# A change to a kernel

A Trainium2 kernel in raw Bass. Each change is traced through the code before it is run; then its result is given, and at the end why.

## The inputs

From the reference program:

~~~python
D_MODEL = 1024
BATCH = 1
SEQ = 256
DEPTH = 1
MEM_LEN = 256
DA_HEADS = 4
DA_HEAD_DIM = 64
DA_V_DIM = 2 * DA_HEAD_DIM
DA_QK_WIDTH = DA_HEADS * 2 * DA_HEAD_DIM
DA_WIDTH = DA_HEADS * DA_V_DIM
RW_HEADS = 4
RW_HEAD_DIM = 64
RW_WIDTH = RW_HEADS * RW_HEAD_DIM
RW_DECAY_LORA = 64
RW_AAA_LORA = 64
RW_GATE_LORA = 128
RW_COLS = 3 * RW_WIDTH + RW_DECAY_LORA + RW_AAA_LORA + RW_GATE_LORA
MEM_HEADS = 4
MEM_HEAD_DIM = 64
MEM_WIDTH = MEM_HEADS * MEM_HEAD_DIM
D_MIX = DA_WIDTH + RW_WIDTH + MEM_WIDTH
D_IN = 2 * DA_QK_WIDTH + DA_WIDTH + RW_COLS + MEM_WIDTH
Q_BLOCK = 128
N_GROUPS = 4
EXPERTS_PER_GROUP = 4
N_EXPERTS = N_GROUPS * EXPERTS_PER_GROUP
TOP_K_IN_GROUP = 2
D_EXPERT = 512
RMS_EPS = 1e-6
RW_GN_EPS = 64e-5
MASK_VALUE = -1e30
DEPTH_2 = 2
HEAD_DIM = 64
N_HEADS = D_MODEL // HEAD_DIM
A_HEADS = N_HEADS // 2
A_BRANCHES = ((128, 1), (512, 4), (2048, 16))
B_HEADS = N_HEADS - A_HEADS
B_Q_RANK = D_MODEL // 4
IDX_HEADS = 8
IDX_DIM = 32
TOPK_MAX = 256
def setup_inputs(seed=0):
    out = dict(first_inputs(seed))
    for name, value in second_inputs(seed + 1).items():
        if name != "x":
            out[name + "_2"] = value
    return out
def setup_inputs(seed=0):
    import zlib
    import numpy as np
    out = dict(_drawn_inputs(seed))
    spreads = {}
    factors = {'da_lambda_q2': 2.722,
     'da_lambda_k2': 22.514,
     'rw_w2': 22.561,
     'rw_k_k': 23.313,
     'rw_k_a': 3.92,
     'rw_gn_w': 18.435,
     'rw_gn_b': 29.231,
     'mem_norm': 7.357,
     'mem_q_norm': 7.652,
     'mem_k_norm': 8.0,
     'b_group_router': 15.965,
     'b_expert_router': 30.75,
     'final_g_2': 23.823,
     'hyb_cq_g_2': 49.007,
     'swa_sinks_2': 11.321,
     'da_q_norm': 8.0,
     'da_k_norm': 5.717,
     'da_lambda_q1': 46.376,
     'da_lambda_k1': 64.0,
     'da_subln': 6.274,
     'ffn_norm': 6.031,
     'norm_g_2': 2.695,
     'rel_bias_table_2': 3.867}
    for name, (base, spread) in spreads.items():
        noise = np.random.default_rng([zlib.crc32(name.encode()), seed]).standard_normal(out[name].shape)
        drawn = base * np.exp(spread * noise) if base else spread * noise
        out[name] = jnp.asarray(drawn.astype(out[name].dtype))
    for name, factor in factors.items():
        out[name] = (out[name] * factor).astype(out[name].dtype)
    return out
~~~

## The kernel

This version passes the check below. Parts that the changes do not touch are left out, as marked.

~~~python
from contextlib import ExitStack
import numpy as np
import concourse.bass as bass
from concourse import mybir
F32 = mybir.dt.float32
F32R = mybir.dt.float32r
I32 = mybir.dt.int32
ALU = mybir.AluOpType
ACT = mybir.ActivationFunctionType
AX = mybir.AxisListType
P = 128
S = 256
T = S // P
D = 1024
# ... lines 15 to 19 left out
BIG = 1e30
GONE = -3e38
D_FF, D_EXPERT, N_EXPERTS = 2816, 512, 16
FF_TILES = D_FF // P
EXPERT_TILES = D_EXPERT // P
MOE_TILES = N_EXPERTS * EXPERT_TILES
N_RW, N_QKV, N_MEM, N_OUT, N_HYB, N_SWA = 3, 5, 2, 3, 8, 4
RW0 = 0
QKV0 = RW0 + N_RW
MEM0 = QKV0 + N_QKV
OUT0 = MEM0 + N_MEM
MOE0 = OUT0 + N_OUT
FFA0 = MOE0 + MOE_TILES
HYB0 = FFA0 + FF_TILES
HOUT0 = HYB0 + N_HYB
FFB0 = HOUT0 + N_OUT
FFC0 = FFB0 + FF_TILES
SWA0 = FFC0 + FF_TILES
SOUT0 = SWA0 + N_SWA
# ... lines 39 to 54 left out
LEVELS = (1, 2, 4, 8, 16, 32, 64)
CONSTS = {}
for _name, _n in (("ident", 128), ("lower_t", 128), ("strict_t", 128), ("level1", 128), ("level_t", 128 * len(LEVELS)),
                  ("causal", 512), ("blockones", 128), ("ones", 128), ("headsel", 8), ("desc16", 32), ("desc4", 8)):
    CONSTS[_name] = sum(n for _, n in CONSTS.values()), _n
CONSTW = sum(n for _, n in CONSTS.values())
DA_SLOPES = [2.0 ** (-8.0 * (h + 1) / 4) for h in range(4)]
# ... lines 62 to 67 stand in the diff
    ctx = ExitStack()
    with ctx:
# ... lines 70 to 72 left out
        def S_(name):
            if name not in sems:
                sems[name] = ctx.enter_context(nc.semaphore(name))
            return sems[name]
# ... lines 77 to 83 left out
        x_res = sb("x_res", [P, T, D])
# ... lines 85 to 87 left out
        const = sb("const", [P, CONSTW])
        posi = sb("posi", [P, S + T], I32)
        stat = sb("stat", [P, 256])
        arena_kb = 78
        arena = sb("arena", [P, arena_kb * 256])
        ps = ctx.enter_context(nc.psum_tensor("ps", [P, 8, 512], F32))
# ... lines 94 to 113 left out
        ident = cst("ident")
        taken = [0]
        def stats(n):
            o = taken[0]
            taken[0] += n
            assert taken[0] <= 256
            return stat[:, o:o + n]
        ssq = stats(2)
        std = stats(2)
        rstd = stats(2)
        nmax = stats(8).rearrange("p (r m) -> p r m", m=2)
        nsink = stats(8).rearrange("p (r m) -> p r m", m=2)
        esink = stats(8).rearrange("p (r m) -> p r m", m=2)
        den = stats(8).rearrange("p (r m) -> p r m", m=2)
        rden = stats(4).rearrange("p (r m) -> p r m", m=2)
        nlam1 = stats(1)
        lamp = stats(2)
        lame = stats(2)
        nlam = stats(1)
        qgain = stats(1)
        mqgain = stats(1)
        mixgain = stats(8)
# ... lines 136 to 141 left out
        m8 = stats(8)
# ... lines 143 to 160 left out
        inv, invt, prod = (at(32 + 4 * i, 8, P) for i in range(3))
        levt = [at(44 + 4 * i, 8, P) for i in range(2)]
# ... lines 163 to 196 left out
        sc, scw, smask = at(13, T, S), at(15, S), at(64, T, S)
# ... lines 198 to 222 left out
        for i in range(N_SWA):
            projections[SWA0 + i] = flat[3 * i:3 * i + 3]
        proj_order = sorted(projections)
# ... lines 226 to 232 stand in the diff
            places, col = [], [at_n, at_n]
            k = 0
            for j, it in enumerate(tiles):
# ... lines 236 to 264 left out
        ATT1, ATT2, ATT3, ATT4 = (0, 12), (12, 20), (20, 28), (28, 44)
# ... lines 266 to 279 left out
        ffs = [(MOE0, MOE_TILES, 0), (FFA0, FF_TILES, MOE_TILES), (FFB0, FF_TILES, MOE_TILES + FF_TILES),
# ... lines 281 to 283 left out
        def ff_loop(eng, tile, tiles):
# ... lines 285 to 290 left out
            tile(tiles - 2)
            tile(tiles - 1)
        block = ctx.enter_context(nc.Block())
        @block.sync
# ... lines 295 to 300 stand in the diff
                for j in range(2):
                    sp.wait_ge(S_("hi_d"), 2 * i + (j + 1))
                    sp.wait_ge(S_("lo_d"), 2 * i + (j + 1))
                    sp.dma_start(raw[:, j, :], wstream[bass.ds(2 * i + (j + 2), 1)].rearrange("o p n -> (o p) n")
                                 ).then_inc(S_(f"raw_full{j}"), 16)
            for n in range(2 + (N_SLOTS - 2) // 2 * 2, N_SLOTS):
                sp.wait_ge(S_("hi_d"), n - 1)
                sp.wait_ge(S_("lo_d"), n - 1)
                load(n, n % 2)
            for t in range(T):
                sp.wait_ge(S_("final"), t + 1)
                sp.dma_start(out[t * P:(t + 1) * P, :], scaled[:, t, :]).then_inc(S_("out_written"), 16)
            sp.wait_ge(S_("out_written"), 16 * T)
        @block.gpsimd
        def _(pool):
# ... lines 316 to 327 left out
            pool.wait_ge(S_("l1t_ready"), 2)
# ... lines 329 to 341 stand in the diff
            for u in range(*ATT3):
                un = units[u]
                w = un["nk"] * P
# ... lines 345 to 353 left out
        def _(act):
            step = [0]
            def link(ins):
                step[0] += 1
                ins.then_inc(S_("act_step"), 1)
                act.wait_ge(S_("act_step"), step[0])
            def split_hi(n, part_, i=None, per=0):
# ... lines 361 to 365 left out
                nc.scalar.activation(w_hi[:, slot, lo:hi], raw[:, slot, lo:hi], ACT.Copy).then_inc(
                    S_(f"hi_{part_}"), 1)
            def proj(n, evacuate=True):
                if n + 1 < N_SLOTS:
                    split_hi(n + 1, "gu")
                    split_hi(n + 1, "d")
                if not evacuate:
                    return
                act.wait_ge(S_("d_used"), n + 1)
                pair, n_first, places = psum_places(n)
                last = None
                groups = []
                for j, it, views in places:
                    if it[0] == "T":
                        groups.append((it[1], views[0]))
                    elif it[0] == "W":
                        groups += [(it[1][:, t, :], views[t][:, 0:8]) for t in range(T)]
                    else:
                        groups += [(it[1][:, t, it[2]:it[2] + P], views[t]) for t in range(T)]
                for dst, src in groups:
                    last = nc.scalar.activation(dst, src, ACT.Copy)
# ... lines 387 to 398 stand in the diff
                    nc.scalar.activation(std, ssq, ACT.Sqrt, bias=RMS_EPS, scale=1.0 / D).then_inc(S_("std_ready"), 1)
                for q in range(4):
                    act.wait_ge(S_("tr_ready"), 4 * c + q + 1)
                    for k in (2 * q, 2 * q + 1):
                        ins = nc.scalar.activation(xT_hi[:, k, :], ps[:, 4 + q, S * (k % 2):S * (k % 2) + S],
                                                   ACT.Copy, scale=n["gain"][:, k:k + 1])
                    ins.then_inc(S_("xt_hi"), 1)
            def exp_unit(u):
                un = units[u]
                w = un["nk"] * P
                act.wait_ge(S_("att_max"), u + 1)
                for m in range(2):
                    ins = nc.scalar.activation(se[:, u % 4, m, 0:w], se[:, u % 4, m, 0:w], ACT.Exp,
                                               bias=nmax[:, u % 4, m:m + 1], accum_out=den[:, u % 4, m:m + 1])
                if un["kind"] == "c":
                    ins = nc.scalar.activation(esink[:, u % 4], nsink[:, u % 4], ACT.Exp)
                ins.then_inc(S_("att_exp"), 1)
            def evac_unit(u):
                un = units[u]
                nb = un["nk"] * (1 if un["kind"] == "da" else 2)
# ... lines 419 to 421 left out
                nc.scalar.activation(pt[:, u % 2, 0:nb].rearrange("p b t -> p (b t)"), ps[:, 4 + u % 2, 0:nb * P],
                                     ACT.Copy).then_inc(S_("att_pt"), 1)
            def attention(u0, u1):
                for i in range(u0, u1 + 3):
                    if i < u1:
                        exp_unit(i)
                    if u0 <= i - 2 < u1:
                        evac_unit(i - 2)
            def feed_forward(n0, tiles, f0):
                def tile(f, i=None, per=0):
                    n = n0 + f
                    if n + 1 < N_SLOTS:
                        split_hi(n + 1, "gu", i, per)
                    act.wait_ge(S_("gu_used"), plus(n + 1, i, per))
                    if f0 + f >= 2:
                        act.wait_ge(S_("h_ready"), plus(f0 + f - 1, i, per))
                    nc.scalar.activation(silu[:, f % 2, :], ps[:, 4 + f % 2, 0:S], ACT.Silu).then_inc(
                        S_("silu_ready"), 1)
# ... lines 440 to 455 stand in the diff
                                 ps[0:16, 1:3, :].rearrange("p v j -> p (v j)"), ACT.Copy).then_inc(S_("vec_ready"), 1)
            for n in range(RW0, QKV0):
                proj(n)
# ... lines 459 to 464 left out
            for j in range(2):
                ins = nc.scalar.activation(two["a"][:, j, :], ps[:, 1, S * j:S * j + S], ACT.Sigmoid,
                                           bias=pc("a0")[:, j:j + 1])
# ... lines 468 to 470 left out
            nc.scalar.activation(g_tok.rearrange("p t s -> p (t s)"), ps[:, 2, :], ACT.Copy).then_inc(S_("g_ready"), 1)
            act.wait_ge(S_("rw_cum"), 1)
            for j in range(2):
                for c in range(T):
                    w = slice(P * c, P * c + P)
                    q = 2 * j + c
                    nc.scalar.activation(two["e1"][:, j, w], two["cum"][:, j, w], ACT.Exp, scale=-KAPPA,
                                         bias=mid[:, q:q + 1])
                    nc.scalar.activation(two["e2"][:, j, w], two["cum"][:, j, w], ACT.Exp, scale=KAPPA,
                                         bias=nmid[:, q:q + 1])
                    nc.scalar.activation(two["e0"][:, j, w], two["cumx"][:, j, w], ACT.Exp, scale=-KAPPA,
                                         bias=mid[:, q:q + 1])
            nc.scalar.activation(fac, fac, ACT.Exp, scale=-KAPPA).then_inc(S_("rw_exp"), 1)
# ... lines 484 to 487 left out
            nc.scalar.activation(rk_sum.rearrange("p t h -> p (t h)"), ps[:, 6, 0:8], ACT.Copy).then_inc(S_("tok_ready"), 1)
            for c in range(T):
                act.wait_ge(S_("rw_gram"), c + 1)
                for i in range(2):
                    ins = nc.scalar.activation(
                        l1t[:, 4 * c + i:4 * c + 4:2, :],
# ... lines 494 to 504 stand in the diff
            act.wait_ge(S_("rw_y"), 1)
            for n in range(QKV0, MEM0):
                proj(n)
# ... lines 508 to 511 left out
            nc.scalar.activation(hss, hss, ACT.Sqrt, bias=RMS_EPS, scale=1.0 / HD).then_inc(S_("head_std"), 1)
# ... lines 513 to 519 left out
            nc.scalar.activation(mkT.rearrange("p j s -> p (j s)"), ps[:, 1, :], ACT.Copy, scale=pc("mem_k")).then_inc(
# ... lines 521 to 523 left out
            nc.scalar.activation(hss[:, 0:8], hss[:, 0:8], ACT.Sqrt, bias=RMS_EPS, scale=1.0 / P).then_inc(
# ... lines 525 to 531 left out
            nc.scalar.activation(rt_e21, rt_d21, ACT.Exp).then_inc(S_("route_exp"), 1)
            for b in range(8):
                act.wait_ge(S_("gate_psum"), b + 1)
                nc.scalar.activation(gate_b[:, 2 * b:2 * b + 2, :].rearrange("p e s -> p (e s)"), ps[:, b % 2, :],
                                     ACT.Copy).then_inc(S_("gate_ready"), 1)
# ... lines 537 to 543 stand in the diff
            nc.scalar.activation(hss[:, 0:2], hss[:, 0:2], ACT.Sqrt, bias=RMS_EPS, scale=1.0 / S).then_inc(
# ... lines 545 to 551 left out
            nc.scalar.activation(qiT.rearrange("p j s -> p (j s)"), ps[:, 7, :], ACT.Copy).then_inc(S_("qb_ready"), 1)
# ... lines 553 to 558 left out
            attention(*ATT2)
            attention(*ATT3)
            norm(6)
            for n in range(HOUT0, FFB0):
# ... lines 563 to 571 stand in the diff
            norm(10)
            for n in range(SOUT0, FFD0):
# ... lines 574 to 580 stand in the diff
            link(ins)
            nc.scalar.activation(std, ssq, ACT.Sqrt, bias=RMS_EPS, scale=1.0 / D).then_inc(S_("std_ready"), 1)
        @block.vector
        def _(dve):
            step = [0]
            tt, ts, stt = nc.vector.tensor_tensor, nc.vector.tensor_scalar, nc.vector.scalar_tensor_tensor
            def link(ins):
                step[0] += 1
                ins.then_inc(S_("dve_step"), 1)
                dve.wait_ge(S_("dve_step"), step[0])
# ... lines 591 to 596 left out
            def proj(n, residual=False):
                if n + 1 < N_SLOTS:
                    split_lo(n + 1, "gu")
                    split_lo(n + 1, "d")
                if residual:
                    dve.wait_ge(S_("d_used"), n + 1)
                    pair, n_first, places = psum_places(n)
                    w = len(places) * P
                    c = places[0][1][2]
                    for t in range(T):
                        ins = tt(x_res[:, t, c:c + w], ps[:, pair + t, 0:w], x_res[:, t, c:c + w], ALU.add)
                    ins.then_inc(S_("evacuated"), 1)
            def norm(c):
                n = norms[c]
                if n["norm"]:
                    dve.wait_ge(S_("std_ready"), normed[c] + 1)
                    link(nc.vector.reciprocal(rstd, std))
                    for t in range(T):
                        ins = ts(scaled[:, t, :], n["src"][:, t, :], rstd[:, t:t + 1], None, ALU.mult)
                    ins.then_inc(S_("xs_ready"), 1)
                for q in range(4):
                    dve.wait_ge(S_("xt_hi"), 4 * c + q + 1)
                    for k in (2 * q, 2 * q + 1):
                        ins = stt(xT_lo[:, k, :], ps[:, 4 + q, S * (k % 2):S * (k % 2) + S], n["gain"][:, k:k + 1],
                                  xT_hi[:, k, :].bitcast(F32), ALU.mult, ALU.subtract)
                    ins.then_inc(S_("xt_lo"), 1)
            def max_unit(u):
                un = units[u]
# ... lines 625 to 628 left out
                dst, src = se[:, r, :, 0:w], ps[:, 2 * (u % 2):2 * (u % 2) + 2, 0:w]
# ... lines 630 to 642 left out
                if un["kind"] == "c":
                    link(ins)
                    ins = tt(nsink[:, r], pr("sinks")[:, 2 * un["j"]:2 * un["j"] + 2], nmax[:, r], ALU.add)
                ins.then_inc(S_("att_max"), 1)
            def combine_unit(u):
                w, r = units[u]["nk"] * P, u % 4
                dve.wait_ge(S_("att_exp"), u + 1)
                link(nc.vector.reciprocal(rden[:, u % 2], den[:, r]))
                link(tt(nlam1, rden[:, u % 2, 1:2], nlam, ALU.mult))
                link(ts(se[:, r, 0, 0:w], se[:, r, 0, 0:w], rden[:, u % 2, 0:1], None, ALU.mult))
                stt(se[:, r, 0, 0:w], se[:, r, 1, 0:w], nlam1, se[:, r, 0, 0:w], ALU.mult, ALU.add).then_inc(
                    S_("att_comb"), 1)
            def out_unit(u):
                un = units[u]
                r, t = u % 4, un["t"]
                dve.wait_ge(S_("att_pv"), u + 1)
                if un["kind"] == "da":
                    nc.vector.tensor_copy(mixed[:, t, P * un["h"]:P * un["h"] + P], ps[:, 6 + u % 2, 0:P]).then_inc(
                        S_("att_out"), 1)
                    return
                if un["kind"] == "c":
                    link(tt(den[:, r], den[:, r], esink[:, r], ALU.add))
                link(nc.vector.reciprocal(rden[:, u % 2], den[:, r]))
# ... lines 666 to 679 stand in the diff
                    n, b = n0 + f, f % 2
                    if n + 1 < N_SLOTS:
                        split_lo(n + 1, "gu", i, per)
                    dve.wait_ge(S_("silu_ready"), plus(f0 + f + 1, i, per))
                    if f >= 2:
                        dve.wait_ge(S_("d_used"), plus(n - 1, i, per))
                    if gated:
                        e = f // EXPERT_TILES
                        g = gate_b[:, e, :] if i is None else gate_b[:, bass.ds(i + e, 1), :].rearrange(
                            "p o s -> p (o s)")
                        tt(silu[:, b, :], silu[:, b, :], g, ALU.mult).then_inc(S_("h_gated"), 1)
                        dve.wait_ge(S_("h_gated"), plus(f + 1, i, per))
                    up = ps[:, 4 + b, S:2 * S]
                    tt(h_hi[:, b, :], up, silu[:, b, :], ALU.mult)
                    tt(h32[:, b, :], up, silu[:, b, :], ALU.mult).then_inc(S_("h_full"), 1)
                    dve.wait_ge(S_("h_full"), plus(f0 + f + 1, i, per))
                    tt(h_lo[:, b, :], h32[:, b, :], h_hi[:, b, :].bitcast(F32), ALU.subtract).then_inc(S_("h_ready"), 1)
# ... lines 697 to 708 stand in the diff
            nc.vector.memset(mixgain[:, 4:8], 1.0)
            nc.vector.memset(onegain, 1.0)
# ... lines 711 to 719 stand in the diff
            for n in range(RW0, QKV0):
                proj(n)
            dve.wait_ge(S_("evacuated"), evac_until(QKV0 - 1))
            tt(rw_d[:, :, 1:S], rw_c[:, :, 0:S - 1], rw_c[:, :, 1:S], ALU.subtract)
# ... lines 724 to 769 left out
            for c in range(T):
                dve.wait_ge(S_("rw_gram"), c + 1)
                for a_bank, i in ((2, 0), (2, 1), (0, 0), (0, 1)):
# ... lines 773 to 775 left out
                    def masked(dst, bank, a, mask):
                        src = ps[:, bank, :].rearrange("p (j a t) -> p j a t", j=2, a=2)[:, :, a, :]
# ... lines 778 to 787 left out
            eye8 = ident.unsqueeze(1).broadcast_to([P, 8, P])
# ... lines 789 to 807 stand in the diff
                    ins = nc.vector.tensor_copy(rhs_sb[:, i:4:2, :], ps[:, i, 0:2 * HD].rearrange("p (j e) -> p j e", j=2))
                ins.then_inc(S_("rhs_ready"), 1)
                dve.wait_ge(S_("rw_u"), c + 1)
                ts(u_sb, ps[:, 2, 0:4 * HD].rearrange("p (h e) -> p h e", h=4), -1.0, None, ALU.mult).then_inc(
# ... lines 812 to 832 left out
            nc.vector.tensor_reduce(v2_, y2, AX.X, ALU.add).then_inc(S_("rw_var"), 1)
# ... lines 834 to 857 left out
            dve.wait_ge(S_("evacuated"), evac_until(OUT0 - 1))
# ... lines 859 to 920 left out
            tt(rt_d21, rt_m2, rt_m1, ALU.subtract).then_inc(S_("route_top"), 1)
# ... lines 922 to 930 left out
            tt(rt_gate, rt_h1, rt_h2, ALU.add).then_inc(S_("gates"), 1)
# ... lines 932 to 938 left out
            dve.wait_ge(S_("evacuated"), evac_until(HOUT0 - 1))
            link(tt(cqsq, cq, cq, ALU.mult))
            nc.vector.tensor_reduce(hss[:, 0:2], cqsq, AX.X, ALU.add).then_inc(S_("cq_ss"), 1)
# ... lines 942 to 947 left out
            for t in range(T):
                w = P * (t + 1)
                s_ = sc[:, t, 0:w]
                dve.wait_ge(S_("relu_ready"), t + 1)
                link(ts(s_, relu[:, 0, 0, 0:w], widx[:, t, 0:1], None, ALU.mult))
                for h in range(1, 8):
                    ins = stt(s_, relu[:, h % 4, h // 4, 0:w], widx[:, t, h:h + 1], s_, ALU.mult, ALU.add)
                    if h < 7:
                        link(ins)
# ... lines 957 to 970 stand in the diff
                proj(n, residual=True)
            norm(7)
            feed_forward(*ffs[2], 2)
# ... lines 974 to 987 left out
            for t in range(T):
                stt(scaled[:, t, :], x_res[:, t, :], rstd[:, t:t + 1], pr("final_g"), ALU.mult, ALU.mult).then_inc(
                    S_("final"), 1)
        @block.tensor
        def _(pe):
            mm = nc.tensor.matmul
# ... lines 994 to 1000 left out
            def norm(c, wait=None):
                n = norms[c]
                if n["norm"]:
                    pe.wait_ge(S_("xs_ready"), normed[c] + 1)
                if wait:
                    pe.wait_ge(S_(wait[0]), wait[1])
                src = scaled if n["norm"] else n["src"]
                for q in range(4):
                    for k in (2 * q, 2 * q + 1):
                        for t in range(T):
# ... lines 1011 to 1018 stand in the diff
                if q >= 2:
                    pe.wait_ge(S_("evacuated"), q - 1)
                pair, n_first, places = psum_places(n)
                s = n % 2
                wv = [w[:, s, :].rearrange("p (k c) -> p k c", k=KD) for w in (w_hi, w_lo)]
                jobs = []
                if n_first:
                    c0, w = n_first[0] * P, len(n_first) * P
                    for t in range(T):
                        jobs.append([(ps[:, pair + t, 0:w], [x[:, k, P * t:P * t + P] for x in (xT_hi, xT_lo)],
                                      [v[:, k, c0:c0 + w] for v in wv]) for k in range(KD)])
                for j, it, views in places:
# ... lines 1031 to 1038 stand in the diff
            def scores_unit(u):
                un = units[u]
                w, t = un["nk"] * P, un["t"]
# ... lines 1042 to 1048 left out
            def trans_unit(u):
                un = units[u]
# ... lines 1051 to 1059 left out
            def pv_unit(u):
                un = units[u]
# ... lines 1062 to 1073 left out
            def attention(u0, u1):
                for i in range(u0, u1 + 3):
                    if i < u1:
                        scores_unit(i)
                    if u0 <= i - 2 < u1:
# ... lines 1079 to 1085 stand in the diff
                    pe.wait_ge(S_("h_ready"), plus(f0 + f + 1, i, per))
                    pe.wait_ge(S_("hi_d"), plus(n + 1, i, per))
                    pe.wait_ge(S_("lo_d"), plus(n + 1, i, per))
                    for t in range(T):
                        for half in range(2):
# ... lines 1091 to 1096 stand in the diff
                    s = n % 2
                    pe.wait_ge(S_("hi_gu"), plus(n + 1, i, per))
                    pe.wait_ge(S_("lo_gu"), plus(n + 1, i, per))
                    if f >= 2:
# ... lines 1101 to 1106 stand in the diff
                    last.then_inc(S_("gu_used"), 1)
                    if f:
# ... lines 1109 to 1114 stand in the diff
            pe.wait_ge(S_("tab_loaded"), 32)
# ... lines 1116 to 1124 stand in the diff
            for j in range(2):
                mm(ps[:, 0, S * j:S * j + S], sw("w2a2")[0:64, P * j:P * j + P], rw_tanh[0:64, :], start=True, stop=True)
            for j in range(2):
                mm(ps[:, 1, S * j:S * j + S], sw("w2a2")[64:128, P * j:P * j + P], rw_x[64:128, 6, :], start=True, stop=True)
# ... lines 1129 to 1136 left out
            pe.wait_ge(S_("evacuated"), evac_until(QKV0 - 1))
# ... lines 1138 to 1150 left out
            for c in range(T):
# ... lines 1152 to 1155 left out
                for j in range(2):
                    for i in range(2):
                        o = slice(HD * i, HD * i + HD)
                        ar = rw_ar[o, j, c].rearrange("p a t -> p (a t)")
                        mm(ps[:, i, S * j:S * j + S], rw_b[o, j, w], ar, start=True, stop=True)
                        mm(ps[:, 2 + i, S * j:S * j + S], rw_k[o, j, w], ar, start=True, stop=True)
                        ins = mm(ps[:, 4 + i, P * j:P * j + P], rw_ar[o, j, c, 0, :], rw_b[o, j, w], start=True, stop=True)
                ins.then_inc(S_("rw_gram"), 1)
# ... lines 1164 to 1181 stand in the diff
                for h in range(4):
                    j, i = h // 2, h % 2
                    o = slice(HD * i, HD * i + HD)
# ... lines 1185 to 1213 left out
            pe.wait_ge(S_("rw_y"), 1)
            for n in range(QKV0, MEM0):
# ... lines 1216 to 1222 stand in the diff
                for h in range(4):
                    for t in range(T):
# ... lines 1225 to 1233 left out
            ins.then_inc(S_("qk_tr"), 1)
            pe.wait_ge(S_("qk_ready"), 2)
# ... lines 1236 to 1243 stand in the diff
                    for x in (xT_hi, xT_lo):
                        ins = mm(ps[:, t, 0:20], x[:, k, P * t:P * t + P].bitcast(F32), rw[:, k, :],
                                 start=k == 0 and x is xT_hi, stop=k == KD - 1 and x is xT_lo)
            ins.then_inc(S_("route_psum"), 1)
            pe.wait_ge(S_("gates"), 1)
            for b in range(8):
                if b >= 2:
                    pe.wait_ge(S_("gate_ready"), b - 1)
                for e in (2 * b, 2 * b + 1):
                    for t in range(T):
                        o = S * (e % 2) + P * t
                        ins = mm(ps[:, b % 2, o:o + P], rt_gate[:, t, e:e + 1].broadcast_to([P, P]), ident, start=True,
# ... lines 1256 to 1267 stand in the diff
                for t in range(T):
                    ins = flip(ps[:, 4, S * k + P * t:S * k + P * t + P], cq[:, t, P * k:P * k + P])
# ... lines 1270 to 1278 left out
            for t in range(T):
                if t:
                    pe.wait_ge(S_("relu_ready"), t)
                for j in range(2):
                    for i in range(4):
                        o = slice(32 * i, 32 * i + 32)
                        ins = mm(ps[:, i, S * j:S * j + S], qiT[o, j, P * t:P * t + P], kiT[o, :], start=True, stop=True)
                ins.then_inc(S_("idx_psum"), 1)
            pe.wait_ge(S_("relu_ready"), T)
            attention(*ATT2)
# ... lines 1289 to 1309 stand in the diff
    for i, tile in enumerate(tiles):
# ... lines 1311 to 1393 left out
    for name, src in (("w0", "rw_w0"), ("a0", "rw_a0"), ("k_k", "rw_k_k"), ("k_a", "rw_k_a"), ("r_k", "rw_r_k"),
                      ("cq_g", "hyb_cq_g_2")):
# ... lines 1396 to 1421 left out
~~~

## The check

Each version is built for the chip and then run in the instruction-level simulator with its race detector on. The run must end, and the outputs must be finite and agree with the reference within bounds. A version can fail by a data race, a semaphore race, a deadlock, NaN or inf, wrong values, a read of memory that it has not written, or a refusal by the build. The simulator fills memory that was never written with NaN and refuses most reads of bytes that still belong to an earlier tile.

## Change 1, to the kernel above

~~~diff
--- before.py
+++ after.py
@@ -62,6 +62,7 @@
 KAPPA = float(np.exp(-0.5))
 LAM_INIT = 0.8 - 0.6
 RMS_EPS = 1e-6
+TOP_ROUNDS = S // 4 // 8
 RW_GN_EPS = 64e-5
 def block_program(nc, wstream, x_in, mem_in, pos_in, pos_cols_in, pcol_in, prow_in, smallw_in, const_in, table_in, bias_lookup_in,
                   bias_dram, out):
@@ -226,7 +227,7 @@
         proj_index = {n: i for i, n in enumerate(proj_order)}
         evac_until = lambda n: proj_index[n] + 1
         def psum_places(n):
-            pair = 4 + 2 * (proj_index[n] % 2)
+            pair = 4 + 2 * ((n - max(b for b in (RW0, QKV0, MEM0, OUT0, HYB0, HOUT0, SWA0, SOUT0) if b <= n)) % 2)
             tiles = projections[n]
             n_first = [j for j, it in enumerate(tiles) if it[0] != "T"]
             at_n = len(n_first) * P
@@ -295,6 +296,7 @@
         def _(sp):
             def load(i, slot):
                 sp.dma_start(raw[:, slot, :], wstream[i]).then_inc(S_(f"raw_full{slot}"), 16)
+            sp.dma_start(x_res[:, :, :], x_in.rearrange("(t p) d -> p t d", p=P)).then_inc(S_("x_loaded"), 16)
             load(0, 0)
             load(1, 1)
             with sp.Fori(0, (N_SLOTS - 2) // 2) as i:
@@ -329,13 +331,13 @@
             pool.wait_ge(S_("elem_done"), 1)
             for i, lvl in enumerate(LEVELS[1:]):
                 if i >= 2:
-                    pool.wait_ge(S_("inv_prod"), i - 1)
+                    pool.wait_ge(S_("inv_prod"), 2 * i - 2)
                 m = cst("level_t")[:, P * (i + 1):P * (i + 2)].unsqueeze(1).broadcast_to([P, 8, P])
                 nc.gpsimd.tensor_tensor(levt[i % 2], l1t, m, ALU.mult).then_inc(S_("lev_ready"), 1)
             pool.wait_ge(S_("rw_y"), 1)
             pool.dma_start(mem_sb[:, :, :], mem_in.rearrange("(t p) d -> p t d", p=P)).then_inc(S_("mem_loaded"), 16)
             pool.wait_ge(S_("vec_stored"), 32)
-            pool.wait_ge(S_("y_added"), 1)
+            pool.wait_ge(S_("y_added"), 2)
             pool.dma_start(zb, bias_dram[0].rearrange("h p c -> p h c")).then_inc(S_("bias_loaded"), 16)
             pool.wait_ge(S_("bias_loaded"), 16)
             pool.wait_ge(S_("key_mask"), T)
@@ -387,12 +389,11 @@
                 last.then_inc(S_("evacuated"), 1)
             def norm(c, wait=None):
                 n = norms[c]
-                if wait:
-                    act.wait_ge(S_(wait[0]), wait[1])
                 if n["norm"]:
                     if c:
                         act.wait_ge(S_("xs_ready"), normed[c])
                     for t in range(T):
+                        act.wait_ge(S_(wait[0]), wait[1] + t if wait[0] == "y_added" else wait[1])
                         ins = nc.scalar.activation(scaled[:, t, :], n["src"][:, t, :], ACT.Square,
                                                    accum_out=ssq[:, t:t + 1])
                     link(ins)
@@ -440,16 +441,15 @@
                     if n + 1 < N_SLOTS:
                         split_hi(n + 1, "d", i, per)
                 ff_loop(act, tile, tiles)
-            act.dma_start(x_res[:, :, :], x_in.rearrange("(t p) d -> p t d", p=P)).then_inc(S_("x_loaded"), 16)
-            act.dma_start(const[:, :], const_in).then_inc(S_("const_loaded"), 16)
             act.dma_start(pcol[:, :], pcol_in).then_inc(S_("pcol_loaded"), 16)
+            act.dma_start(ident, const_in[:, 0:P]).then_inc(S_("ident_loaded"), 16)
+            act.dma_start(const[:, P:CONSTW], const_in[:, P:CONSTW]).then_inc(S_("const_loaded"), 16)
+            act.wait_ge(S_("pcol_loaded"), 16)
+            norm(0, ("x_loaded", 16))
             split_hi(0, "gu")
             split_hi(0, "d")
+            act.wait_ge(S_("lam_sum"), 1)
             act.wait_ge(S_("const_loaded"), 16)
-            act.wait_ge(S_("pcol_loaded"), 16)
-            act.wait_ge(S_("setup_done"), 1)
-            norm(0, ("x_loaded", 16))
-            act.wait_ge(S_("lam_sum"), 1)
             nc.scalar.activation(lame, ps[:, 0, 0:2], ACT.Exp).then_inc(S_("lam_exp"), 1)
             act.wait_ge(S_("vec_psum"), 1)
             nc.scalar.activation(vec_sb[0:16].rearrange("p v j -> p (v j)"),
@@ -494,11 +494,12 @@
                         ps[:, i, :].rearrange("p (j a t) -> p j a t", j=2, a=2)[:, :, 0, :], ACT.Copy)
                 ins.then_inc(S_("l1t_ready"), 1)
             for i in range(len(LEVELS) - 1):
-                act.wait_ge(S_("inv_prod"), i + 1)
-                if i:
-                    act.wait_ge(S_("inv_mm"), i)
-                nc.scalar.activation(prod[:, 0:4].rearrange("p u t -> p (u t)"), ps[:, 0, :], ACT.Copy).then_inc(
-                    S_("prod_ready"), 1)
+                for g in range(T):
+                    act.wait_ge(S_("inv_prod"), 2 * i + g + 1)
+                    if i:
+                        act.wait_ge(S_("inv_mm"), 2 * i - 1 + g)
+                    nc.scalar.activation(prod[:, 4 * g:4 * g + 4].rearrange("p u t -> p (u t)"), ps[:, g, :], ACT.Copy
+                                         ).then_inc(S_("prod_ready"), 1)
             act.wait_ge(S_("rw_var"), 1)
             nc.scalar.activation(rw_st[:, 8:16], rw_st2[:, 0:8], ACT.Sqrt, bias=RW_GN_EPS, scale=1.0 / HD).then_inc(
                 S_("rw_gnstd"), 1)
@@ -537,7 +538,7 @@
             feed_forward(*ffs[0])
             norm(4, ("y_added", 1))
             feed_forward(*ffs[1])
-            norm(5, ("y_added", 2))
+            norm(5, ("y_added", 3))
             for n in range(HYB0, HOUT0):
                 proj(n)
             act.wait_ge(S_("cq_ss"), 1)
@@ -563,9 +564,9 @@
                 proj(n, evacuate=False)
             norm(7, ("evacuated", evac_until(FFB0 - 1)))
             feed_forward(*ffs[2])
-            norm(8, ("y_added", 3))
+            norm(8, ("y_added", 5))
             feed_forward(*ffs[3])
-            norm(9, ("y_added", 4))
+            norm(9, ("y_added", 7))
             for n in range(SWA0, SOUT0):
                 proj(n)
             attention(*ATT4)
@@ -574,7 +575,7 @@
                 proj(n, evacuate=False)
             norm(11, ("evacuated", evac_until(FFD0 - 1)))
             feed_forward(*ffs[4])
-            act.wait_ge(S_("y_added"), 5)
+            act.wait_ge(S_("y_added"), 2 * len(ffs))
             act.wait_ge(S_("xs_ready"), sum(n["norm"] for n in norms))
             for t in range(T):
                 ins = nc.scalar.activation(scaled[:, t, :], x_res[:, t, :], ACT.Square, accum_out=ssq[:, t:t + 1])
@@ -666,14 +667,27 @@
                 tt(mixed[:, t, un["col"]:un["col"] + P].rearrange("p (m e) -> p m e", m=2),
                    ps[:, 6 + u % 2, 0:P].rearrange("p (m e) -> p m e", m=2),
                    rden[:, u % 2].unsqueeze(2).broadcast_to([P, 2, HD]), ALU.mult).then_inc(S_("att_out"), 1)
-            def attention(u0, u1):
-                for i in range(u0, u1 + 3):
+            def attention(u0, u1, rounds=()):
+                for i in range(u0, u1 + 4):
                     if i < u1:
                         max_unit(i)
                     if u0 <= i - 1 < u1 and units[i - 1]["kind"] == "da":
                         combine_unit(i - 1)
-                    if u0 <= i - 3 < u1:
-                        out_unit(i - 3)
+                    for r in rounds[2 * (i - u0):2 * (i - u0) + 2] if i < u1 else rounds[2 * (u1 - u0):]:
+                        top_round(*r)
+                    if i >= u1:
+                        rounds = ()
+                    if u0 <= i - 4 < u1:
+                        out_unit(i - 4)
+            def top_round(t, r):
+                w = P * (t + 1)
+                s_ = sc[:, t, 0:w]
+                src = s_ if r == 0 else scw[:, 0:w]
+                link(nc.vector.max(m8, src))
+                link(nc.vector.match_replace(scw[:, 0:w], m8, src, GONE))
+                if r == TOP_ROUNDS - 1:
+                    link(tt(smask[:, t, 0:w], scw[:, 0:w], s_, ALU.is_equal))
+                    ts(smask[:, t, 0:w], smask[:, t, 0:w], -BIG, None, ALU.mult).then_inc(S_("key_mask"), 1)
             def feed_forward(n0, tiles, f0, index):
                 gated = index == 0
                 def tile(f, i=None, per=0):
@@ -697,12 +711,12 @@
                     if n + 1 < N_SLOTS:
                         split_lo(n + 1, "d", i, per)
                 ff_loop(dve, tile, tiles)
-                dve.wait_ge(S_("d_used"), n0 + tiles)
                 for t in range(T):
+                    dve.wait_ge(*((S_("d_used"), n0 + tiles) if t else (S_("y_tile"), index + 1)))
                     for half in range(2):
                         ins = stt(x_res[:, t, 512 * half:512 * half + 512], ps[:, 2 * t + half, :],
                                   1.0 if gated else 0.5, x_res[:, t, 512 * half:512 * half + 512], ALU.mult, ALU.add)
-                ins.then_inc(S_("y_added"), 1)
+                    ins.then_inc(S_("y_added"), 1)
             dve.wait_ge(S_("pcol_loaded"), 16)
             ts(qgain, pc("da_q"), HD ** -0.5, None, ALU.mult)
             ts(mqgain, pc("mem_q"), HD ** -0.5, None, ALU.mult)
@@ -711,9 +725,9 @@
             for h in range(4):
                 ts(mixgain[:, h:h + 1], pc("subln"), 1.0 - LAM_INIT, None, ALU.mult)
             tt(lamp, pc("lam_q"), pc("lam_k"), ALU.mult).then_inc(S_("setup_done"), 1)
+            norm(0)
             split_lo(0, "gu")
             split_lo(0, "d")
-            norm(0)
             dve.wait_ge(S_("lam_exp"), 1)
             link(tt(nlam, lame[:, 1:2], lame[:, 0:1], ALU.subtract))
             link(ts(nlam, nlam, -LAM_INIT, None, ALU.add))
@@ -789,19 +803,17 @@
             tt(inv, eye8, inv, ALU.subtract)
             dve.wait_ge(S_("l1t_ready"), 2)
             link(tt(invt, l1t, cst("level_t")[:, 0:P].unsqueeze(1).broadcast_to([P, 8, P]), ALU.mult))
-            tt(invt, eye8, invt, ALU.subtract).then_inc(S_("inv_ready"), 1)
+            for g in range(T):
+                v = invt[:, 4 * g:4 * g + 4]
+                tt(v, eye8[:, 0:4], v, ALU.subtract).then_inc(S_("inv_ready"), 1)
             for i in range(len(LEVELS) - 1):
-                dve.wait_ge(S_("inv_prod"), i + 1)
-                if i:
-                    dve.wait_ge(S_("inv_mm"), i)
-                nc.vector.tensor_copy(prod[:, 4:8].rearrange("p u t -> p (u t)"), ps[:, 1, :]).then_inc(
-                    S_("prod_ready"), 1)
-                dve.wait_ge(S_("inv_mm"), i + 1)
-                for mat, bank in ((inv, 2), (invt, 4)):
-                    for g in range(2):
-                        v = mat[:, 4 * g:4 * g + 4].rearrange("p u t -> p (u t)")
-                        ins = tt(v, v, ps[:, bank + g, :], ALU.subtract)
-                ins.then_inc(S_("inv_ready"), 1)
+                for g in range(T):
+                    dve.wait_ge(S_("inv_mm"), 2 * i + g + 1)
+                    for mat, bank in ((inv, 2), (invt, 4)):
+                        if mat is invt or i < len(LEVELS) - 2:
+                            v = mat[:, 4 * g:4 * g + 4].rearrange("p u t -> p (u t)")
+                            ins = tt(v, v, ps[:, bank + g, :], ALU.subtract)
+                    ins.then_inc(S_("inv_ready"), 1)
             for c in range(T):
                 dve.wait_ge(S_("rw_rhs"), c + 1)
                 for i in range(2):
@@ -957,14 +969,8 @@
                 ins.then_inc(S_("idx_sum"), 1)
                 dve.wait_ge(S_("idx_sum"), t + 1)
                 link(tt(s_, s_, cst("causal")[:, S * t:S * t + w], ALU.add))
-                for r in range(8):
-                    src = s_ if r == 0 else scw[:, 0:w]
-                    link(nc.vector.max(m8, src))
-                    link(nc.vector.match_replace(scw[:, 0:w], m8, src, GONE))
-                link(tt(smask[:, t, 0:w], scw[:, 0:w], s_, ALU.is_equal))
-                ts(smask[:, t, 0:w], smask[:, t, 0:w], -BIG, None, ALU.mult).then_inc(S_("key_mask"), 1)
             dve.wait_ge(S_("bias_loaded"), 16)
-            attention(*ATT2)
+            attention(*ATT2, rounds=[(t, r) for t in range(T) for r in range(TOP_ROUNDS)])
             attention(*ATT3)
             norm(6)
             for n in range(HOUT0, FFB0):
@@ -1011,8 +1017,10 @@
                             o = S * (k % 2) + P * t
                             ins = flip(ps[:, 4 + q, o:o + P], src[:, t, P * k:P * k + P])
                     ins.then_inc(S_("tr_ready"), 1)
-                pe.wait_ge(S_("xt_lo"), 4 * c + 4)
-            def proj(n):
+            def transposed(c, k):
+                if c is not None and k % 2 == 0:
+                    pe.wait_ge(S_("xt_lo"), 4 * c + k // 2 + 1)
+            def proj(n, c=None):
                 for s in ("hi_gu", "lo_gu", "hi_d", "lo_d"):
                     pe.wait_ge(S_(s), n + 1)
                 q = proj_index[n]
@@ -1031,8 +1039,9 @@
                     if it[0] == "T":
                         jobs.append([(views[0], [v[:, k, P * j:P * j + P] for v in wv],
                                       [x[:, k, :] for x in (xT_hi, xT_lo)]) for k in range(KD)])
-                for job in jobs:
+                for i, job in enumerate(jobs):
                     for k, (o, st, mv) in enumerate(job):
+                        transposed(None if i else c, k)
                         a, b = mm3(o, st, mv, k == 0, k == KD - 1)
                 a.then_inc(S_("gu_used"), 1)
                 b.then_inc(S_("d_used"), 1)
@@ -1079,7 +1088,7 @@
                         trans_unit(i - 2)
                     if u0 <= i - 3 < u1:
                         pv_unit(i - 3)
-            def feed_forward(n0, tiles, f0):
+            def feed_forward(n0, tiles, f0, call):
                 def down(f, i=None, per=0):
                     n, b = n0 + f, f % 2
                     s = n % 2
@@ -1091,6 +1100,8 @@
                             c = GU + 512 * half
                             _, last = mm3(ps[:, 2 * t + half, :], [h[:, b, P * t:P * t + P] for h in (h_hi, h_lo)],
                                           [w[:, s, c:c + 512] for w in (w_hi, w_lo)], f == 0, f == tiles - 1)
+                        if f == tiles - 1 and t == 0:
+                            last.then_inc(S_("y_tile"), 1)
                     last.then_inc(S_("d_used"), 1)
                 def tile(f, i=None, per=0):
                     n, b = n0 + f, f % 2
@@ -1101,6 +1112,7 @@
                         pe.wait_ge(S_("h_ready"), plus(f0 + f - 1, i, per))
                     for g in range(2):
                         for k in range(KD):
+                            transposed(None if f or g else call, k)
                             c = (g * KD + k) * P
                             _, last = mm3(ps[:, 4 + b, S * g:S * g + S], [w[:, s, c:c + P] for w in (w_hi, w_lo)],
                                           [x[:, k, :] for x in (xT_hi, xT_lo)], k == 0, k == KD - 1)
@@ -1109,6 +1121,8 @@
                         down(f - 1, i, per)
                 ff_loop(pe, tile, tiles)
                 down(tiles - 1)
+            pe.wait_ge(S_("ident_loaded"), 16)
+            norm(0)
             pe.wait_ge(S_("const_loaded"), 16)
             pe.wait_ge(S_("setup_done"), 1)
             mm(ps[:, 0, 0:2], cst("ones"), lamp, start=True, stop=True).then_inc(S_("lam_sum"), 1)
@@ -1116,9 +1130,8 @@
             for v in range(2):
                 ins = mm(ps[0:16, 1 + v, :], tab[0:34, :], oh[0:34, v, :], start=True, stop=True)
             ins.then_inc(S_("vec_psum"), 1)
-            norm(0)
             for n in range(RW0, QKV0):
-                proj(n)
+                proj(n, 0 if n == RW0 else None)
             pe.wait_ge(S_("smallw_loaded"), 16)
             pe.wait_ge(S_("rw_act_in"), 1)
             pe.wait_ge(S_("vec_ready"), 1)
@@ -1164,18 +1177,21 @@
             pe.wait_ge(S_("gram_masked"), T)
             for i in range(len(LEVELS) - 1):
                 pe.wait_ge(S_("lev_ready"), i + 1)
-                pe.wait_ge(S_("inv_ready"), i + 1)
-                for u in range(8):
-                    ins = mm(ps[:, u // 4, P * (u % 4):P * (u % 4) + P], levt[i % 2][:, u, :], inv[:, u, :], start=True,
-                             stop=True)
-                ins.then_inc(S_("inv_prod"), 1)
-                pe.wait_ge(S_("prod_ready"), 2 * i + 2)
-                for u in range(8):
-                    c = slice(P * (u % 4), P * (u % 4) + P)
-                    mm(ps[:, 2 + u // 4, c], invt[:, u, :], prod[:, u, :], start=True, stop=True)
-                    ins = mm(ps[:, 4 + u // 4, c], prod[:, u, :], invt[:, u, :], start=True, stop=True)
-                ins.then_inc(S_("inv_mm"), 1)
-            pe.wait_ge(S_("inv_ready"), len(LEVELS))
+                for g in range(T):
+                    pe.wait_ge(S_("inv_ready"), 2 * i + g + 1)
+                    for u in range(4):
+                        ins = mm(ps[:, g, P * u:P * u + P], levt[i % 2][:, 4 * g + u, :], inv[:, 4 * g + u, :],
+                                 start=True, stop=True)
+                    ins.then_inc(S_("inv_prod"), 1)
+                for g in range(T):
+                    pe.wait_ge(S_("prod_ready"), 2 * i + g + 1)
+                    for u in range(4 * g, 4 * g + 4):
+                        c = slice(P * (u % 4), P * (u % 4) + P)
+                        if i < len(LEVELS) - 2:
+                            mm(ps[:, 2 + g, c], invt[:, u, :], prod[:, u, :], start=True, stop=True)
+                        ins = mm(ps[:, 4 + g, c], prod[:, u, :], invt[:, u, :], start=True, stop=True)
+                    ins.then_inc(S_("inv_mm"), 1)
+            pe.wait_ge(S_("inv_ready"), 2 * len(LEVELS))
             for c in range(T):
                 if c:
                     pe.wait_ge(S_("s0_ready"), 1)
@@ -1216,7 +1232,7 @@
                 proj(n)
             norm(1, ("evacuated", evac_until(MEM0 - 1)))
             for n in range(MEM0, OUT0):
-                proj(n)
+                proj(n, 1 if n == MEM0 else None)
             pe.wait_ge(S_("evacuated"), evac_until(OUT0 - 1))
             pe.wait_ge(S_("qk_scaled"), 1)
             for a in range(2):
@@ -1236,8 +1252,9 @@
             attention(*ATT1)
             norm(2, ("mixed_ready", 1))
             for n in range(OUT0, MOE0):
-                proj(n)
+                proj(n, 2 if n == OUT0 else None)
             norm(3)
+            pe.wait_ge(S_("xt_lo"), 4 * 3 + 4)
             rw = sw("router").rearrange("p (k c) -> p k c", k=KD)
             for t in range(T):
                 for k in range(KD):
@@ -1256,12 +1273,12 @@
                                  stop=True)
                 ins.then_inc(S_("gate_psum"), 1)
             pe.wait_ge(S_("gate_ready"), 8)
-            feed_forward(*ffs[0])
+            feed_forward(*ffs[0], None)
             norm(4)
-            feed_forward(*ffs[1])
+            feed_forward(*ffs[1], 4)
             norm(5)
             for n in range(HYB0, HOUT0):
-                proj(n)
+                proj(n, 5 if n == HYB0 else None)
             pe.wait_ge(S_("evacuated"), evac_until(HOUT0 - 1))
             pe.wait_ge(S_("cq_scaled"), 1)
             for k in range(2):
@@ -1289,21 +1306,21 @@
             attention(*ATT3)
             norm(6, ("att_out", ATT3[1]))
             for n in range(HOUT0, FFB0):
-                proj(n)
+                proj(n, 6 if n == HOUT0 else None)
             norm(7)
-            feed_forward(*ffs[2])
+            feed_forward(*ffs[2], 7)
             norm(8)
-            feed_forward(*ffs[3])
+            feed_forward(*ffs[3], 8)
             norm(9)
             for n in range(SWA0, SOUT0):
-                proj(n)
+                proj(n, 9 if n == SWA0 else None)
             pe.wait_ge(S_("evacuated"), evac_until(SOUT0 - 1))
             attention(*ATT4)
             norm(10, ("att_out", ATT4[1]))
             for n in range(SOUT0, FFD0):
-                proj(n)
+                proj(n, 10 if n == SOUT0 else None)
             norm(11)
-            feed_forward(*ffs[4])
+            feed_forward(*ffs[4], 11)
 def _tiles(w, n):
     return [w[:, P * j:P * j + P].reshape(KD, P, P).transpose(1, 0, 2) for j in range(n)]
 def _projection_slots(out, at, tiles):
~~~

### Trace

1. The hunks in order.
- `TOP_ROUNDS = S // 4 // 8`: 256/4/8 = 8.
- `psum_places`: bank pair parity now restarts in each projection group.
- sync: `x_res` load moves here (`x_loaded`).
- gpsimd: `inv_prod` target 2i-2; `y_added` 2.
- ACT norm: wait moved inside the t loop. ACT start: `ident` loaded apart from the rest of `const`; norm(0) earlier.
- ACT: both halves of `prod` copied there, per g; `y_added` targets 1, 3, 5, 7 and 10.
- DVE attention: loop to `u1 + 4`, `out_unit(i - 4)`, `top_round` interleaved (`m8`, `scw`, `smask`, `key_mask`).
- DVE feed_forward: `y_tile`, `y_added` per t. DVE setup: norm(0) before split_lo.
- DVE and PE inverse: per g semaphores; last `inv` update dropped.
- PE: `xt_lo` waits moved into the first job; `y_tile`; norm(0) first.

2. Bank pairs. Every group's first projection now takes pair 4 (banks 4, 5). RW uses 4,6,4 and QKV0 takes 4 again. Does its own wait cover the reuse? proj_index is 3, so it asks only `evacuated` >= 2, which leaves projection 2 open. PE has already executed `pe.wait_ge(S_("evacuated"), evac_until(QKV0 - 1))`. QKV to MEM is closed by norm(1)'s `evac_until(MEM0 - 1)`. MEM to OUT, HYB to HOUT and SWA to SOUT have printed waits also. Inside a group, n and n-2 share a pair and `q - 1` evacuations cover n-2. Closed.

3. `transposed(c, k)`. Transposes fill banks 4+q. The first job with n_first writes `ps[:, pair + 0]`, bank 4, and its k=0 waits `xt_lo` >= 4c+1, after ACT and DVE have read bank 4. k=2, 4, 6 wait 4c+2 to 4c+4, so later jobs in bank 5 come after all reads. Feed-forward f=0 also writes bank 4 with the same waits in g=0. The router after norm(3) has its own wait of 16. Where a first job is a T tile, its view is in left-out lines.

4. Startup. `CONSTS` gives ident offset 0, width 128, so the two loads cover `const` without overlap. PE waits `ident_loaded` before norm(0), and `const_loaded` before `cst("ones")`. ACT waits `pcol_loaded` and `x_loaded` for norm(0). Is there a cycle? ACT ssq/std -> DVE `xs_ready` -> PE `tr_ready` -> ACT `xt_hi` -> DVE `xt_lo`; none needs a weight split. DVE's memsets precede `xs_ready` in its FIFO, so the lost `setup_done` wait is replaced by a chain before ACT reads a gain. Later, `lam_sum` follows `setup_done`. Closed.

5. Norm waits and y_added. Each call now adds 2. norm(4) waits 1, 2; norm(5) 3, 4; norm(8) 5, 6; norm(9) 7, 8; the end 10 with five calls. gpsimd's 2 equals the end of call 0. For t=0 DVE waits `y_tile` index+1, incremented by the last matmul into bank 1; the Trainium skill says matmuls complete in program order, so banks 0 and 1 are finished while PE writes 2 and 3. t=1 waits `d_used`. Closed. Calls of ACT norm with left-out arguments cannot be checked here.

6. Inverse. Start: `inv_ready` 1, 2. Level i, group g: PE waits 2i+g+1, writes bank g, `inv_prod` becomes 2i+g+1; ACT copies, with `inv_mm` >= 2i-1+g protecting the former `prod` half (level 1, g 0: 1; level 5, g 1: 10). PE writes banks 2+g and 4+g; DVE reads them after `inv_mm` 2i+g+1 and raises `inv_ready` to 2i+g+3, the next level's target. Final 2+12 = 14 = 2*7. levt at i=2 is rewritten after `inv_prod` >= 2, both groups of level 0. The last level drops `inv` in both PE and DVE. Whether left-out lines read `inv` afterwards is not visible. The counts close.

7. Rounds in ATT2 = (12, 20). 16 rounds, two per trip for i = 12..19: `rounds[0:2]` at 12, `[8:10]` at 16, `[14:16]` at 19; the slice after that is empty. `key_mask` reaches 2 at i=19. The steps are linked, with `sc` finished by the linked causal add. No round is lost.

8. Attention lag: does PE still advance? At its trip i PE runs scores(i), trans(i-2), pv(i-3). pv(i-3) reuses the bank of unit i-5, whose output DVE reads at trip i-1, after pv(i-5) at PE trip i-2. No cycle in the visible order.

9. Attention lag: are the rings deep enough? `den = stats(8)` viewed `(r m)` with m=2 has 4 slots; units u and u-4 share one. DVE trip i now runs `max_unit(i)`, whose end does `ins.then_inc(S_("att_max"), 1)`, then rounds, and only then `out_unit(i - 4)`.
   ACT's `exp_unit(u)` is printed whole: `act.wait_ge(S_("att_max"), u + 1)`, then Exp with `accum_out=den[:, u % 4, m:m + 1]`. It has no wait on `att_out`.
   Take i=16. DVE max_unit(16) raises `att_max` to 17. ACT may now write `den[:, 0]` for unit 16. DVE has yet to run out_unit(12), which, for a unit not of kind "da", does `link(nc.vector.reciprocal(rden[:, u % 2], den[:, r]))` with r = 12 % 4 = 0. Both touch den slot 0, ACT writing and DVE reading, and nothing orders them.

10. Could another wait order that pair? An order with ACT first would need out_unit(12) to wait for att_exp 17; its wait is `att_pv` >= 13, and pv(12) depends on unit 12's own exp and transposes. An order with DVE first would need exp_unit(16) to wait for out_unit(12); `att_max` 17 is raised earlier in DVE's order. Before the change out(12) ran at i=15, ahead of max_unit(16), so the att_max chain ordered it. The left-out lines of evac_unit sit at unit 13 and earlier on ACT ahead of exp_unit(16), and could not need out(12) without being new waits. So the order is really lost.

11. Is the kind in ATT2 not "da"? combine_unit and the two-map branch belong to "da"; with 4 heads and two token tiles da makes eight units at the front. Later ranges include kind "c", for which `esink` is stored by `u % 4` too: at i=32 exp_unit(32) writes `den[:, 0]` and `esink[:, 0]` while out_unit(28) does `tt(den[:, r], den[:, r], esink[:, r], ALU.add)`. So the hazard recurs in ATT4. In ATT2 two rounds lie between the release and the read, so ACT has ample time to write and unit 12 would be divided by unit 16's sum.

12. Weighing. Projections, startup, y_added and the inverse close on visible lines. The den ring is four deep, and an output lag of four released only after the next `att_max` makes it one slot short. The overlap is unordered on every schedule, so the race detector should report it before outputs are compared; wrong denominators would be the numerical consequence. Forecast: a data race on `den` between ACT's exp_unit(u) and DVE's out_unit(u-4).

Verdict before the run: it fails with a data race (chance of passing: 4 in 100).

### Result

The version failed with a data race.

~~~text
RaceCondition: Single-core race (core 0)
READ(stat) without proper synchronization with prior op WRITE(stat) which is Activation instruction #563, but this READ is only synchronized with Activation instructions through #559.
Prior Instruction I-867 : ACT Activation wait:S[att_max]>=17 out=[dt.float32@arena_set+16896:[[19968, 128], [1, 128]], dt.float32@stat_set+30:[[256, 128], [1, 1]]] in=[dt.float32@arena_set+16896:[[19968, 128], [1, 128]], dt.float32@stat_set+6:[[256, 128], [1, 1]], 1, 0] func=ActivationFunctionType.Exp 
Current Instruction I-2447 : DVE Reciprocal wait:S[att_pv]>=13 out=[dt.float32@stat_set+38:[[256, 128], [1, 2]]] in=[dt.float32@stat_set+30:[[256, 128], [1, 2]]]  update:S[dve_step]++1
~~~

## Trying a fix

Step 9 found it. `stat_set+30` is `den` slot 0: the Exp behind `att_max`>=17 is unit 16's write, and the Reciprocal behind `att_pv`>=13 is unit 12's read. The output must precede the next `max_unit` of its slot; lag three restores that, also for `esink`.

~~~diff
--- before.py
+++ after.py
@@ -669,5 +669,5 @@
                    rden[:, u % 2].unsqueeze(2).broadcast_to([P, 2, HD]), ALU.mult).then_inc(S_("att_out"), 1)
             def attention(u0, u1, rounds=()):
-                for i in range(u0, u1 + 4):
+                for i in range(u0, u1 + 3):
                     if i < u1:
                         max_unit(i)
@@ -678,6 +678,6 @@
                     if i >= u1:
                         rounds = ()
-                    if u0 <= i - 4 < u1:
-                        out_unit(i - 4)
+                    if u0 <= i - 3 < u1:
+                        out_unit(i - 3)
             def top_round(t, r):
                 w = P * (t + 1)
~~~

`out_unit(12)` now runs at i=15, ahead of `max_unit(16)`, so `att_max` 17 releases the Exp only after the slot was read; ATT4 gets the same order. The last trip, u1+2, still outputs unit u1-1, and all 16 rounds stay in trips 12 to 19. Remaining risks are hidden faults: `sc`, `scw` or `smask` may share arena bytes with buffers of ATT2 through left-out lines, and the later feed-forwards may not have been reached. Chance of passing: 86 in 100.

The patched version passed the check.

The passing run confirms the restored order in the simulator; it was not run on a chip. The patch cures the fault and gives up the change's fourth trip of output lag, keeping the interleaved rounds. "The output must precede the next `max_unit` of its slot" is too strong: `exp_unit(u)` could instead wait on `att_out` for unit u-4. No other printed place shows the slip.

## Why change 1 failed

The deciding rule comes from the code and the message: a write on one engine that reuses a slot must be ordered after the last read of it on another engine, by a wait or by a chain of them. Before the change, DVE's program order followed by the `att_max` wait was that chain. The Trainium skill's overview says engines are independent and synchronise only through semaphores, so on a chip ACT could overwrite unit 12's sum before it is read (not run).

The trace in hindsight. The forecast before the run was right. Steps 9 and 10 decided it, and the conclusion of both holds. One argument of step 10 does not follow: a wait in the left-out lines of `evac_unit` need not be new to order the pair, since an unchanged one could have done so. The message settles the point, because it shows the read ordered only after an earlier Activation instruction. The recounts agree: 16 rounds, `inv_ready` 14, `y_added` 10, slot 32 % 4 = 28 % 4 = 0.

Steps 3, 5, 6 and 10 lean on left-out lines. Step 11 guesses unit kinds, though the message's reciprocal confirms that unit 12 is not "da". Its `esink` collision in ATT4 was not reached in the failing version; the patched version removes it by the restored order. Since the patched version leaves the other changes alone and passes, the projection, startup, `y_added` and inverse doubts are settled for the simulator.

To carry over. When a compute consumer in a software-pipelined loop is moved later, recount every ring it reads: the producer's release for unit u + depth, an increment on a compute instruction of the consumer's engine, must come after the consumer of unit u in program order, or a wait or an explicit drain must order them.
